# A change to a kernel

A Trainium2 kernel in raw Bass. Each change is traced through the code before it is run; then its result is given, and at the end why.

## The inputs

From the reference program:

~~~python
D_MODEL = 1024
BATCH = 1
SEQ = 2048
DEPTH = 1
DEC_BATCH = 1
DEC_SEQ = 32
PAST_LEN = 512
CHUNK = 64
WINDOW = 128
BAND_CHUNKS = WINDOW // CHUNK
CACHE_WIN = min(WINDOW, PAST_LEN)
HEAD_DIM = 64
N_Q_HEADS = 8
N_KV_HEADS = 2
GQA_GROUP = N_Q_HEADS // N_KV_HEADS
ATT_WIDTH = N_Q_HEADS * HEAD_DIM
KV_WIDTH = N_KV_HEADS * HEAD_DIM
ATT_SCALE = HEAD_DIM ** -0.5
RWKV_HEADS = 8
RWKV_HEAD = 64
RWKV_WIDTH = RWKV_HEADS * RWKV_HEAD
DECAY_LORA = 64
AAA_LORA = 64
GATE_LORA = 128
SHIFT_WIDTH = 3 * RWKV_WIDTH + DECAY_LORA + AAA_LORA + GATE_LORA
SHIFT_SPLITS = (RWKV_WIDTH, 2 * RWKV_WIDTH, 3 * RWKV_WIDTH,
                3 * RWKV_WIDTH + DECAY_LORA, 3 * RWKV_WIDTH + DECAY_LORA + AAA_LORA)
N_BRANCH = 2
GATE_WIDTH = N_BRANCH * D_MODEL
OFF_K = ATT_WIDTH
OFF_V = OFF_K + KV_WIDTH
OFF_RW = OFF_V + KV_WIDTH
OFF_GATE = OFF_RW + SHIFT_WIDTH
IN_WIDTH = OFF_GATE + GATE_WIDTH
D_FF = ((8 * D_MODEL + 3 * 256 - 1) // (3 * 256)) * 256
RMS_EPS = 1e-6
def setup_inputs(seed: int = 0) -> dict:
    key = jax.random.key(seed)
    ks = jax.random.split(key, 32)
    f32 = jnp.float32
    L = DEPTH
    nrm = lambda k, shape, scale: jax.random.normal(k, shape, f32) * scale
    return {
        'x_prompt': nrm(ks[0], (BATCH, SEQ, D_MODEL), 1.0),
        'x_sample': nrm(ks[1], (DEC_BATCH, DEC_SEQ, D_MODEL), 1.0),
        'cache_attn_k': nrm(ks[2], (L, DEC_BATCH, CACHE_WIN, N_KV_HEADS, HEAD_DIM), 1.0),
        'cache_attn_v': nrm(ks[3], (L, DEC_BATCH, CACHE_WIN, N_KV_HEADS, HEAD_DIM), 1.0),
        'state_rwkv': nrm(ks[4], (L, DEC_BATCH, RWKV_HEADS, RWKV_HEAD, RWKV_HEAD), 0.5),
        'state_shift': nrm(ks[5], (L, DEC_BATCH, 1, SHIFT_WIDTH), 1.0),
        'norm1_g': 1.0 + nrm(ks[6], (L, D_MODEL), 0.1),
        'w_in': nrm(ks[7], (L, D_MODEL, IN_WIDTH), D_MODEL ** -0.5),
        'attn_sinks': nrm(ks[8], (L, N_Q_HEADS), 1.0),
        'mu_shift': jax.random.uniform(ks[9], (L, SHIFT_WIDTH), f32),
        'w0': -1.0 + nrm(ks[10], (L, RWKV_WIDTH), 0.5),
        'w2': nrm(ks[11], (L, DECAY_LORA, RWKV_WIDTH), 0.5 * DECAY_LORA ** -0.5),
        'a0': nrm(ks[12], (L, RWKV_WIDTH), 0.1),
        'a2': nrm(ks[13], (L, AAA_LORA, RWKV_WIDTH), 0.5 * AAA_LORA ** -0.5),
        'g2': nrm(ks[14], (L, GATE_LORA, RWKV_WIDTH), GATE_LORA ** -0.5),
        'k_k': 1.0 + nrm(ks[15], (L, RWKV_WIDTH), 0.1),
        'k_a': 1.0 + nrm(ks[16], (L, RWKV_WIDTH), 0.1),
        'r_k': nrm(ks[17], (L, RWKV_HEADS, RWKV_HEAD), 0.1),
        'lnx_g': 1.0 + nrm(ks[18], (L, RWKV_WIDTH), 0.1),
        'lnx_b': nrm(ks[19], (L, RWKV_WIDTH), 0.02),
        'w_branch': nrm(ks[20], (L, N_BRANCH, ATT_WIDTH, D_MODEL), ATT_WIDTH ** -0.5),
        'w_out': nrm(ks[21], (L, D_MODEL, D_MODEL), D_MODEL ** -0.5),
        'norm2_g': 1.0 + nrm(ks[22], (L, D_MODEL), 0.1),
        'w_ffn_gate': nrm(ks[23], (L, D_MODEL, D_FF), D_MODEL ** -0.5),
        'w_ffn_up': nrm(ks[24], (L, D_MODEL, D_FF), D_MODEL ** -0.5),
        'w_ffn_down': nrm(ks[25], (L, D_FF, D_MODEL), D_FF ** -0.5),
        'final_norm_g': 1.0 + nrm(ks[26], (D_MODEL,), 0.1),
    }
def setup_inputs(seed=0):
    import zlib
    import numpy as np
    out = dict(_drawn_inputs(seed))
    spreads = {}
    factors = {'attn_sinks': 8.0, 'lnx_b': 8.0}
    for name, (base, spread) in spreads.items():
        noise = np.random.default_rng([zlib.crc32(name.encode()), seed]).standard_normal(out[name].shape)
        drawn = base * np.exp(spread * noise) if base else spread * noise
        out[name] = __import__('jax').numpy.asarray(drawn.astype(out[name].dtype))
    for name, factor in factors.items():
        out[name] = (out[name] * factor).astype(out[name].dtype)
    return out
~~~

## The kernel

This version passes the check below. Parts that the changes do not touch are left out, as marked.

~~~python
from contextlib import ExitStack
import concourse.bass as bass
from concourse import mybir
F32 = mybir.dt.float32
F32R = mybir.dt.float32r
ALU = mybir.AluOpType
ACT = mybir.ActivationFunctionType
AX = mybir.AxisListType.X
D = 1024
CH = 64
NSAMP = 32
KD = D // 128
# ... lines 13 to 18 left out
BT = 512
NB = 4
MT = BT + NSAMP
# ... lines 22 to 24 left out
PW = BT + CH
# ... lines 26 to 33 left out
SCALE = 64 ** -0.5
EXPM05 = 0.6065306597126334
LN2 = 0.6931471805599453
RMS_EPS = 1e-6
# ... lines 38 to 44 stand in the diff
def tokens(b):
    own = [(slice(0, BT), slice(CH + b * BT, CH + b * BT + BT))]
    return own + [(slice(BT, MT), slice(0, NSAMP))] if b == NB - 1 else own
def down_order(g, first):
# ... lines 49 to 70 left out
        self.quanta, self.tiles, self.units, self.start, self.by = [], [], [], {}, {}
# ... lines 72 to 118 left out
        self.by[stage, b, i] = t
# ... lines 120 to 157 left out
        for first in range(0, KD, per):
# ... lines 159 to 175 left out
def steps(engine, first, sample):
    chs = (0,) if sample else (0, 1)
    def each(*names):
        return [f"{n}{c}" for c in chs for n in names]
    def by(*names):
# ... lines 181 to 189 stand in the diff
            s += [f"{n}0"] + ([] if sample else [f"{n}E1", f"{n}O1"])
            if n in ("pt3", "dt"):
                s += ["svE0", "svO0"] if n == "pt3" else ["svE1", "svO1"] * (not sample)
        return s
# ... lines 194 to 205 stand in the diff
        return ["rwl"]
    if engine == "T2":
        return each("q0", "o1", "sa", "ds", "o2") + ["mean", "var"]
    s = ["s", "vt", "z", "a", "kn", "ptr", "pv", "x", "bo"]
    return s + by("lm", "s1_", "s2_", "s3_") + ["xv0"] + by("s4_", "tok", "s5_") + ["xv1"] * (not sample) + by("s6_", "s7_", "s8_", "lv") + ["g"]
# ... lines 211 to 213 left out
        self.sample, self.first = g == NB * NPAIR, g == 0
        self.chs = (0,) if self.sample else (0, 1)
# ... lines 216 to 221 left out
        self.before = before
        self.when = {}
    def at(self, engine, name):
        return self.base[engine] + (self.names[engine].index(name) + 1)
# ... lines 226 to 229 left out
    def t(self, visit, part=0.0):
        a, z = self.when[visit]
        return a + part * (z - a)
# ... lines 233 to 245 left out
        own = [p for p in pairs if p.b == b]
# ... lines 247 to 250 left out
        for p, after in zip(own, own[1:] + [None]):
# ... lines 252 to 256 left out
        at, open_ = start, {}
# ... lines 258 to 268 left out
def run(*streams):
# ... lines 270 to 274 left out
    while heads:
        head = min(heads, key=lambda x: x[0:2])
# ... lines 277 to 288 left out
def hybrid_layer(nc, x, w, col, mats, loras, kv_cache, st_in, shift_in,
# ... lines 290 to 296 left out
    with ExitStack() as ctx:
        def sem(name):
            return ctx.enter_context(nc.semaphore(name))
# ... lines 300 to 305 left out
        def place(name, shape, at, dt=F32):
            return nc.alloc_sbuf_tensor_at(name, shape, dt, offset=at)
        def new(name, shape, dt=F32):
            at = cursor[0]
            cursor[0] += size(shape)
            return place(name, shape, at, dt)
# ... lines 312 to 320 left out
        fh, fl = planes("fh", 4, at_r4), planes("fl", 4, at_r4 + 16 * MT)
# ... lines 322 to 329 left out
        ath = place("ath", [128, 4, PW], at_q, F32R)
        rwh, atl, rwl = rw_planes("rwh", 0), rw_planes("atl", 4), rw_planes("rwl", 8)
# ... lines 332 to 334 left out
        wh = [new(f"wh{i}", [128, WP], F32R) for i in range(4)]
        wl = [new(f"wl{i}", [128, WP], F32R) for i in range(4)]
        e1, acc, accn, rs = (new(n, [128, MT]) for n in ("e1", "acc", "accn", "rs"))
        cst = new("cst", [128, NCOL])
# ... lines 339 to 345 stand in the diff
        vmask = new("vmask", [128, CH])
        st = new("st", [128, 4, CH])
        pcol = new("pcol", [128, 8])
        sinks = new("sinks", [128, 2, 4])
        mxs = new("mxs", [128, 3, 8])
        at_s = cursor[0]
        kk, zz, aa, bon, cc, pp, ip, kt = (new(n, [128, 4, 128]) for n in "kk_ zz_ aa_ bon cc_ pp_ ip_ kt_".split())
# ... lines 353 to 358 left out
        at_y = cursor[0]
        yd, yo, xd, pt, zl = ([new(f"{n}{c}", [128, 4, CH]) for c in range(2)] for n in ("yd", "yo", "xd", "pt", "zl"))
        assert cursor[0] <= nc.sbuf_usable_end, cursor[0]
        xy = [place(f"xy{c}", [128, 2, 4, CH], at_s + (0, 5)[c] * 2048) for c in range(2)]
        xy4 = [place(f"xyb{c}", [128, 2, 4, CH], at_s + (4, 1)[c] * 2048) for c in range(2)]
        ptb = place("ptb", [128, 4, CH], at_s + 2 * 2048)
        pts = [[pt[0]] * 6, [ptb, pt[1]] * 3]
        sm = place("sm", [128, 2, 4, 128], at_lm - 4096)
# ... lines 367 to 372 stand in the diff
        at_b = at_m + 2 * KD * 4 * MT
        gb = [place(f"gb{i}", [128, 2, BT], at_b + i * 4096) for i in range(2)]
        gb3 = [place(f"gbl{i}", [128, 2, MT], at_b + i * 8 * MT) for i in range(2)]
        nsum, nrs, nt0 = (place(n, [128, MT], at_b + 8192 + i * 4 * MT) for i, n in enumerate(("nsum", "nrs", "nt0")))
# ... lines 377 to 379 left out
        PS = ctx.enter_context(nc.psum_tensor("PS", [128, 8, 512], F32))
        ini, ld, cst_ld = sem("ini"), sem("ld"), sem("cst_ld")
        w_ld = [sem(f"w_ld{i}") for i in range(2)]
        kept_ld, kept_st = ([sem(f"{n}{i}") for i in range(4)] for n in ("kept_ld", "kept_st"))
        hi_done, lo_done = sem("hi_done"), sem("lo_done")
        dense = sem("dense_quanta")
        evac = {"V": sem("dve_evac"), "A": sem("act_evac")}
        xs_a, fix, lmu, lor, gp1, lead_kv = (sem(n) for n in ("xs_act", "xs_first", "lead_mu", "lora_in", "gate_in", "lead_kv"))
        xin_ld = [sem(f"xin_ld{k}") for k in range(KD)]
        xres_ld = [sem(f"xres_ld{k}") for k in range(KD)]
        y_st = [sem(f"y_st{k}") for k in range(KD)]
        y_done = sem("y_done")
        g_st = [sem(f"g_st{k}") for k in range(KD)]
        g_ld = [sem(f"g_ld{i}") for i in range(2)]
        m_sum, m_hi, m_lo = sem("m_sum"), sem("m_hi"), sem("m_lo")
        f_e, f_acc, f_hi, f_lo = sem("f_e"), sem("f_acc"), sem("f_hi"), sem("f_lo")
        f_t = sem("f_tanh")
        h_t, h_hi, h_lo = sem("h_t"), sem("h_hi"), sem("h_lo")
        raw_hi, raw_lo, raw_p, f_s, f_v = sem("raw_hi"), sem("raw_lo"), sem("raw_p"), sem("f_scaled"), sem("f_prod")
        n1_sq, n1_add, n1_ms, n1_rs = sem("n1_sq"), sem("n1_add"), sem("n1_ms"), sem("n1_rs")
# ... lines 400 to 407 stand in the diff
            return plan.by[stage, b, i]
        def freed(t):
            e, n = plan.freed[t.n]
# ... lines 411 to 468 left out
                    return tile("W", b - 1, k).last + {"rawhi": 2.4, "sq": 3.4, "rawlo": 3.6, "add": 4.6}[part]
# ... lines 470 to 483 left out
                    return tile("W", b, k).last + {"sq": 2.4, "add": 3.7}[part]
# ... lines 485 to 493 left out
        def _(sp):
# ... lines 495 to 552 left out
                        t = tile("G", b, i)
# ... lines 554 to 572 left out
            def y_out():
# ... lines 574 to 579 left out
                first = CH + (NB - 1) * BT
# ... lines 581 to 586 left out
            def small():
                yield -100.0
                sp.dma_start(cst[:], col).then_inc(cst_ld, 16)
                for k in range(KD):
# ... lines 591 to 597 stand in the diff
                    sp.dma_start(sinks[half_rows(1 - par), 1, :], col[half_rows(par), cols]).then_inc(ld, 16)
                sp.dma_start(lora[:], loras).then_inc(ld, 16)
                sp.dma_start(kvp[:, :, KS:KS + CH], kv_cache[:, :, CH:2 * CH]).then_inc(ld, 16)
                sp.dma_start(shin[:], shift_in.rearrange("p a w -> p (a w)")).then_inc(ld, 16)
                sp.dma_start(kv_s[:, :, 0:128 - NSAMP], kv_cache[:, :, NSAMP:128]).then_inc(s_out, 16)
                t = tile("A", NB - 1, NRW + 5)
# ... lines 604 to 611 left out
                sp.wait_ge(V2, p.at("V2", "st21"))
# ... lines 613 to 615 left out
                sp.wait_ge(T2, p.at("T2", "o21"))
# ... lines 617 to 619 left out
                sp.wait_ge(V2, p.at("V2", "st20"))
# ... lines 621 to 626 left out
        def _(pe):
            def product():
                for n, (t, p, k) in enumerate(plan.quanta):
                    yield float(n)
                    piece, first = 2 * (n // KD) + p // 4, n == t.q[0]
# ... lines 632 to 638 left out
                    if first and t.n >= 3:
                        pe.wait_ge(*freed(plan.tiles[t.n - 3]))
                        for before in plan.tiles[t.n - 2:t.n]:
                            if before.spread != t.spread:
                                pe.wait_ge(*freed(before))
# ... lines 644 to 656 left out
                    elif t.stage == "Ba":
                        mv = (ath, atl)
                        if t.i == 0 and first:
                            pe.wait_ge(V2, last_pair(b).all("V2"))
                            pe.wait_ge(A2, last_pair(b).all("A2"))
# ... lines 662 to 669 left out
                    else:
                        mv = (fh[b], fl[b])
                        s = t.i // KD
                        if t.stage != "Fd1" and n < tile(t.stage, b, s * KD).q[0] + KD:
                            pe.wait_ge(f_lo, NFF * b + sum(GROUPS[:s]) + k + 1)
# ... lines 675 to 687 left out
            def norms1():
                for u, b in enumerate(USES):
                    yield n1_tag(b, 0, "ms")
                    if b == 0:
                        pe.wait_ge(ld, LDALL)
# ... lines 693 to 697 left out
            def norms2():
                for m, (what, b) in enumerate(SUMS):
# ... lines 700 to 703 left out
                        pe.wait_ge(n1_rs, 2 * len(USES))
                    if what[1:]:
                        pe.matmul(PS[:, 6 + int(what[1]), 0:HT], mat[:, M_ONE], accn[:, share(what, b)],
# ... lines 707 to 712 stand in the diff
                    mm = pe.matmul(PS[dst(c, par), bank_, col_ + CH * j:col_ + CH * j + CH],
                                   lhs(r, j, par), rhs(r, j, par), start=True, stop=True)
                return mm
            def of(t):
# ... lines 717 to 719 left out
            def own(c, par):
                return half_rows(par)
# ... lines 722 to 731 left out
            def front(pr):
                step = Order(pr, "T")
                W, n, b, prev = pr.w, pr.n, pr.b, pr.before
                def flat(t):
                    return t[:].rearrange("p a w -> p (a w)")[:, 0:4 * W]
# ... lines 737 to 739 left out
                if prev:
                    pe.wait_ge(V, prev.all("V"))
                    pe.wait_ge(A, prev.at("A", "gc"))
                pe.wait_ge(*freed(tile("A", b, NRW + 5)))
                if b == NB - 1:
                    pe.wait_ge(*freed(tile("G", b, 2 * KD - 1)))
# ... lines 746 to 752 left out
                mm.then_inc(Tn, 1)
# ... lines 754 to 756 left out
                mm.then_inc(Tn, 1)
# ... lines 758 to 762 left out
                pe.wait_ge(A, pr.at("A", "vt"))
# ... lines 764 to 766 left out
                    a = low_rank(3, slice(64, 128), 0, 12, j)
                step("z")
                z.then_inc(Tn, 1)
# ... lines 770 to 778 stand in the diff
                for c in pr.chs:
                    for j in range(4):
                        mm = pe.transpose(PS[:, 3 + c, 128 * j:128 * j + 128], sm[:, c, j, :], mat[:, M_ID])
                step("ptr")
                mm.then_inc(Tn, 1)
                yield pr.t("PV")
                pe.wait_ge(A, pr.at("A", f"ptr{pr.chs[-1]}"))
# ... lines 786 to 791 left out
                mm.then_inc(Tn, 1)
                pe.wait_ge(V, pr.at("V", "btO"))
                if prev:
                    pe.wait_ge(V2, prev.at("V2", "oc"))
                for j in range(4):
                    for c in pr.chs:
                        mm = tiles(c, own, home, 3 + 3 * c, 0, lambda r, j, par: ra[r, j * n + c, 1, :],
                                   lambda r, j, par: bkk[r, j * n + c, par ^ c, :], j)
# ... lines 800 to 808 stand in the diff
                                   lambda r, j, par: mat[r, M_ID, r], j)
                    step(f"xv{c}")
                    mm.then_inc(Tn, 1)
                yield pr.t("LM")
                pe.wait_ge(V, pr.at("V", "bv"))
                pe.wait_ge(A, pr.at("A", "ath"))
                if prev:
                    pe.wait_ge(V2, prev.at("V2", "oc"))
                    pe.wait_ge(A2, prev.at("A2", "v1"))
                for c in pr.chs:
# ... lines 819 to 825 left out
                    mm.then_inc(Tn, 1)
# ... lines 827 to 831 left out
                for j in range(4):
                    for c in pr.chs:
                        mm = tiles(c, home, own, 5 + 2 * c, 256, of(xd[c]), of(yd[c]), j)
                        if j == 3:
                            step(f"s1_{c}")
                            mm.then_inc(Tn, 1)
                yield pr.t("S2")
                for c in pr.chs:
                    pe.wait_ge(V, pr.at("V", f"lmE{c}"))
                    pe.wait_ge(A, pr.at("A", f"xy2{c}"))
                    if c == 0:
                        pe.wait_ge(G, pr.at("G", "pt10"))
# ... lines 844 to 849 left out
                for j in range(4):
                    for c in pr.chs:
                        mm = tiles(c, own, home, 5 + 2 * c, 0, part(xy[c], 0), of(pts[c][0]), j)
                        if j == 3:
                            step(f"s2_{c}")
                            mm.then_inc(Tn, 1)
                yield pr.t("S3")
                for c in pr.chs:
                    pe.wait_ge(V, pr.at("V", "pt2" + last(c)))
                    pe.wait_ge(A, pr.at("A", f"xy4{c}"))
# ... lines 860 to 933 left out
                for j in range(4):
                    for c in pr.chs:
                        mm = tiles(c, away, own, 5 + 2 * c, 0, lambda r, j, par: lm[c][r, par, j, CH:128],
                                   lambda r, j, par: sv[c][r, j, par, :], j)
                        if j == 3:
                            step(f"lv{c}")
                            mm.then_inc(Tn, 1)
# ... lines 941 to 944 left out
                mm.then_inc(Tn, 1)
                step.end()
            def tail(pr):
                step = Order(pr, "T2")
                W, n, prev = pr.w, pr.n, pr.before
                def flat(t):
                    return t[:].rearrange("p a w -> p (a w)")[:, 0:4 * W]
                b0_, b1_ = 6, 7
                for c in pr.chs:
                    yield pr.t(f"Q{c}")
                    if c:
                        pe.wait_ge(V2, pr.at("V2", "oO0"))
                    elif pr.sample:
                        pe.wait_ge(st_ld, 16)
                    elif prev:
                        pe.wait_ge(V2, prev.at("V2", "st21"))
# ... lines 961 to 963 left out
                    pe.wait_ge(A, pr.at("A", f"zl{pr.chs[-1]}"))
                    for j in range(4):
                        first = tiles(c, own, home, b1_, 0, lambda r, j, par: ra[r, j * n + c, 1, :], of(st), j)
                        mm = tiles(c, own, away, b0_, 0, of(st), lambda r, j, par: ra[r, j * n + c, 0, :], j)
                    step(f"q0{c}")
                    first.then_inc(T2, 1)
                    step(f"o1{c}")
                    mm.then_inc(T2, 1)
                    yield pr.t(f"SA{c}")
                    pe.wait_ge(V2, pr.at("V2", "xO1" if c else "x0"))
# ... lines 974 to 976 left out
                    mm.then_inc(T2, 1)
                    yield pr.t(f"DO{c}")
                    pe.wait_ge(V2, pr.at("V2", f"saO{c}"))
# ... lines 980 to 984 left out
                    mm.then_inc(T2, 1)
                    pe.wait_ge(A2, pr.at("A2", f"o1{c}"))
                    for j in range(4):
                        for par in range(2):
                            mm = pe.matmul(PS[half_rows(1 - par), b0_, CH * j:CH * j + CH], sv[c][:, j, par, :],
                                           lm[c][:, par, j, 0:CH], start=True, stop=True)
# ... lines 991 to 1003 stand in the diff
        def _(act):
            loaded = [None]
            def table(name):
# ... lines 1007 to 1013 left out
            def rounding():
                for h in (2 * u + i for u in plan.fresh for i in range(2)):
# ... lines 1016 to 1023 left out
                    act.activation(wh[h % 4][:], src, ACT.Copy).then_inc(hi_done, 1)
            def shifted():
                for b in range(NB):
                    for i in range(NRW):
                        t = tile("A", b, i)
# ... lines 1029 to 1037 left out
                        act.activation(view(rw[:, i, 0:T], b), product_, ACT.Copy, scale=omu[:, i:i + 1]).then_inc(xs_a, 1)
                        if b >= 2 and i == 0:
                            act.wait_ge(lmu, b - 1)
                        act.activation(lead[b % 2][:, i:i + 1], last, ACT.Copy).then_inc(xs_a, 1)
                        if b == NB - 1:
                            act.activation(shs[:, i:i + 1], PS[:, bank(t) + 1, HT - 1:HT], ACT.Copy).then_inc(xs_a, 1)
                    yield tile("A", b, NRW - 1).last + 4.2
                    act.wait_ge(*freed(tile("A", b, NRW - 1)))
# ... lines 1046 to 1053 left out
                        t = tile("G", b, i)
# ... lines 1055 to 1069 left out
            def ffn():
                for b in range(NB):
                    T = width(b)
                    for j in range(NFF):
# ... lines 1074 to 1092 left out
                        act.activation(fh[b][:, k, 0:T], acc[:, 0:T], ACT.Copy).then_inc(f_hi, 1)
                        if b == NB - 1 and j == NFF - 1:
                            log_table()
            def raw_first():
                for k in range(KD):
                    yield n1_tag(0, k, "rawhi")
                    act.wait_ge(xin_ld[k], loads(0))
                    act.activation(mh[0][:, k, :], xin[:, k, 0:BT], ACT.Copy, scale=cst[:, C_N1 + k:C_N1 + k + 1]).then_inc(raw_hi, 1)
            def norm1():
                for u, b in enumerate(USES):
                    bb = min(b, NB - 1)
                    T = width(bb)
                    for k in range(KD):
                        if b == NB:
                            yield n1_tag(b, k, "rawhi")
                            act.wait_ge(*freed(tile("W", bb, k)))
# ... lines 1109 to 1117 left out
                            act.wait_ge(*freed(tile("W", bb, k)))
# ... lines 1119 to 1121 left out
                                act.wait_ge(s, p.all(e))
                        if k >= 3:
                            act.wait_ge(n1_add, (KD - 1) * u + k - 2)
                        out = nsum if k == 0 else nt[k % 2]
                        act.activation(out[:, 0:T], src, ACT.Square).then_inc(n1_sq, 1)
                    yield n1_tag(b, 0, "ln")
                    act.wait_ge(n1_ms, u + 1)
                    log_table()
                    act.activation(view(nrs[:, 0:T], bb), sums(bb, 6), ACT.Ln, bias=bias[:, 0:1], scale=1.0 / D).then_inc(n1_rs, 1)
                    yield n1_tag(b, 0, "ex")
                    act.wait_ge(n1_rs, 2 * u + 1)
                    act.activation(nrs[:, 0:T], nrs[:, 0:T], ACT.Exp, scale=-0.5).then_inc(n1_rs, 1)
                    for k in range(KD) if b < NB else ():
                        yield n1_tag(b, k, "hi")
# ... lines 1136 to 1138 left out
                        act.activation(hh[bb][:, k, 0:T], nt[k % 2][:, 0:T], ACT.Copy).then_inc(h_hi, 1)
            def norm2(which):
                sq = [acc, e1]
                for m in which:
                    what, b = SUMS[m]
                    own = share(what, b)
                    for k in range(KD):
# ... lines 1146 to 1149 left out
                                act.wait_ge(*freed(tile("A", 0, NRAW - 1)))
                        else:
                            act.wait_ge(*freed(tile("W", b, k) if what == "N" else final(what, b, k)))
# ... lines 1153 to 1163 left out
                        act.activation(out[:, own], xres[b][:, k, own], ACT.Square).then_inc(n2_sq, 1)
# ... lines 1165 to 1177 left out
                    for k in range(KD) if what[0] != "F" else ():
# ... lines 1179 to 1181 left out
                        act.activation(hh[b][:, k, own], ring[k % 7][:, own], ACT.Copy).then_inc(h_hi, 1)
# ... lines 1183 to 1188 left out
            def front(pr):
                step = Order(pr, "A")
                W, n, b = pr.w, pr.n, pr.b
                def v4(t):
                    return t[:].rearrange("p a w -> p (a w)")[:, 0:4 * W]
                def go(name, out, in_, func, **kw):
# ... lines 1195 to 1205 stand in the diff
                    for j in range(4):
                        tanh_table()
                        go(f"{name}{j}", v4(out)[:, W * j:W * j + W], PS[:, bank_, W * j:W * j + W], ACT.Tanh,
                           scale=0.5, bias=half0[:, j:j + 1])
                yield pr.t("KG", 0.12)
                act.wait_ge(V, pr.at("V", "msk" if pr.sample or pr.first else f"sub{pr.chs[-1]}"))
# ... lines 1212 to 1215 left out
                act.wait_ge(V, pr.at("V", "n1"))
                log_table()
                go("n2", v4(pp), v4(pp), ACT.Ln, scale=2.0 ** 20)
                act.wait_ge(A, pr.at("A", "n2"))
                go("n3", v4(pp), v4(pp), ACT.Exp, scale=-0.5, bias=bias[:, 2:3])
                yield pr.t("KG", 0.6)
                act.wait_ge(G, pr.at("G", "cm"))
                go("pm", v4(zz), v4(zz), ACT.Exp, scale=-0.5 * EXPM05)
                act.wait_ge(G, pr.at("G", "kkn"))
                go("p", v4(pp), v4(cc), ACT.Exp, scale=-0.5 * EXPM05)
                go("ip", v4(ip), v4(cc), ACT.Exp, scale=0.5 * EXPM05)
                yield pr.t("PTR", 0.3)
                act.wait_ge(Tn, pr.at("T", "ptr"))
# ... lines 1229 to 1234 stand in the diff
                   PS[:, 5, 0:256 * n].rearrange("p (c a w) -> p a c w", c=n, a=4), ACT.Copy)
                def flat2(t):
                    return t[:].rearrange("p k a w -> p (k a w)")
                def fl_(t):
                    return t[:].rearrange("p a w -> p (a w)")
                def copies(name, st_, out, bank_, width_):
                    for c in pr.chs:
                        act.wait_ge(Tn, pr.at("T", f"{st_}{c}"))
# ... lines 1243 to 1259 left out
                act.wait_ge(Tn, pr.at("T", "g"))
                go("gc", gg[:, 0:n], PS[:, 3, 0:4 * W].rearrange("p (a c w) -> p c a w", a=4, c=n), ACT.Copy, scale=0.5)
                step.end()
            def tail(pr):
                step = Order(pr, "A2")
                W = pr.w
                def fl(t):
                    return t[:].rearrange("p a w -> p (a w)")[:, 0:4 * W]
                def v4(t):
                    return fl(t).rearrange("p (a w) -> p a w", a=4)
                def go(name, out, in_, func, **kw):
                    step(name)
                    act.activation(out, in_, func, **kw).then_inc(A2, 1)
                for c in pr.chs:
                    yield pr.t(f"Q{c}", 0.5)
# ... lines 1275 to 1283 stand in the diff
                go("v1", fl(oo), PS[:, 7, 0:4 * W], ACT.Ln, bias=bias[:, 1:2], scale=1.0 / 64)
                act.wait_ge(A2, pr.at("A2", "v1"))
                go("v2", fl(oo), fl(oo), ACT.Exp, scale=-0.5)
                yield pr.t("VAR", 0.8)
                act.wait_ge(V2, pr.at("V2", "gate"))
# ... lines 1289 to 1295 left out
        def _(pool):
            def leads():
                for b in range(NB):
                    yield Q["A", b] + 2.2
                    if b:
# ... lines 1301 to 1304 left out
                        pool.wait_ge(T2, last_pair(b - 1).all("T2"))
# ... lines 1306 to 1314 left out
            def front(pr):
                step = Order(pr, "G")
                W, n, b = pr.w, pr.n, pr.b
                def own(name):
                    pool.wait_ge(G, pr.at("G", name))
                def v4(t):
                    return t[:].rearrange("p a w -> p (a w)")[:, 0:4 * W].rearrange("p (a w) -> p a w", a=4)
                def tt_(name, out, a, bb_, op):
                    step(name)
                    pool.tensor_tensor(out, a, bb_, op).then_inc(G, 1)
# ... lines 1325 to 1327 left out
                pool.wait_ge(Tn, pr.at("T", "s"))
# ... lines 1329 to 1332 left out
                pool.wait_ge(V, pr.at("V", "scan"))
# ... lines 1334 to 1370 left out
        def _(dve):
# ... lines 1372 to 1413 left out
            def projections():
                for b in range(NB):
                    for i in range(NRW):
                        t = tile("A", b, i)
# ... lines 1418 to 1437 left out
                    if b:
# ... lines 1439 to 1441 left out
                        first = rw[:, :, 0:1].rearrange("p a w -> p (a w)")
                        dve.tensor_tensor(first, first, leadmu[:], ALU.add).then_inc(fix, 1)
                        if b == NB - 1:
                            first = rw[:, :, BT:BT + 1].rearrange("p a w -> p (a w)")
# ... lines 1446 to 1451 left out
                        t = tile("A", b, NRW + i)
# ... lines 1453 to 1456 left out
                            dve.tensor_copy(view(q[:, i, 0:T], b), psv(t)).then_inc(evac["V"], 1)
# ... lines 1458 to 1461 left out
                            dve.tensor_copy(kvp[:, i - 4, CH:KS], psv(t)).then_inc(evac["V"], 1)
# ... lines 1463 to 1504 left out
                        t = tile("W", b, k)
# ... lines 1506 to 1531 left out
                            dve.sem_inc(evac["V"], 1)
# ... lines 1533 to 1550 left out
                dve.tensor_tensor(view(e1[:, 0:T], b), psv(t), r, ALU.mult).then_inc(evac["V"], 1)
# ... lines 1552 to 1561 left out
                dve.tensor_tensor(view(acc[:, 0:T], b), psv(u), r, ALU.mult).then_inc(evac["V"], 1)
# ... lines 1563 to 1603 left out
            def norm2(which):
                sq = [acc, e1]
                for m in which:
# ... lines 1607 to 1614 left out
                    for k in range(KD):
# ... lines 1616 to 1621 left out
                        first, gain = (KD * N1[b], C_N1) if what == "X" else (KD * N2[b], C_N2)
# ... lines 1623 to 1631 left out
            def front(pr):
                step = Order(pr, "V")
                W, n, b = pr.w, pr.n, pr.b
                def own(name):
                    dve.wait_ge(V, pr.at("V", name))
                def fl_(t):
                    return t[:].rearrange("p a w -> p (a w)")[:, 0:4 * W]
                def v4(t):
                    return fl_(t).rearrange("p (a w) -> p a w", a=4)
# ... lines 1641 to 1648 left out
                def tt_(name, out, a, bb_, op):
                    step(name)
                    dve.tensor_tensor(out, a, bb_, op).then_inc(V, 1)
# ... lines 1652 to 1665 left out
                dve.wait_ge(Tn, pr.at("T", "s"))
                for c in pr.chs:
                    lo, hi = (0, CH + NSAMP) if pr.sample else (CH, 128) if pr.first and c == 0 else (0, 128)
                    step(f"mx{c}")
                    dve.tensor_reduce(m0[:, 4 * c:4 * c + 4], q4(3 + c, 128)[:, :, lo:hi], AX, ALU.max).then_inc(V, 1)
# ... lines 1671 to 1673 left out
                for c in pr.chs:
                    stt_(f"sub{c}", sm[:, c], q4(3 + c, 128), SCALE,
                         m0[:, 4 * c:4 * c + 4].unsqueeze(2).to_broadcast([128, 4, 128]), ALU.mult, ALU.subtract)
                if pr.first or pr.sample:
                    own(f"sub{pr.chs[-1]}")
                    step("msk")
# ... lines 1680 to 1685 stand in the diff
                dve.wait_ge(A, pr.at("A", "z3"))
                ts_("zp", fl_(zz), fl_(zz), 1.0, ALU.add)
                vm = vmask[:].unsqueeze(1).to_broadcast([128, 4, CH])
                own("zp")
# ... lines 1690 to 1696 left out
                dve.wait_ge(A, pr.at("A", "es"))
# ... lines 1698 to 1701 left out
                own("den")
                step("rec")
                dve.reciprocal(m2_, m2_).then_inc(V, 1)
                own("rec")
# ... lines 1706 to 1713 stand in the diff
                stt_("kt2", v4(kt), v4(kt), 1.0, xs(4), ALU.add, ALU.mult)
                if pr.sample:
                    own("kt2")
                    tt_("ktm", v4(kt), v4(kt), vm, ALU.mult)
                yield pr.t("KG", 0.75)
                dve.wait_ge(G, pr.at("G", "kkn"))
# ... lines 1720 to 1724 left out
                dve.wait_ge(A, pr.at("A", "ip"))
                if pr.before:
                    dve.wait_ge(T2, pr.before.at("T2", f"o1{pr.before.chs[-1]}"))
# ... lines 1728 to 1732 left out
                if pr.before:
                    dve.wait_ge(V2, pr.before.at("V2", f"st2{pr.before.chs[-1]}"))
                step("pc")
                dve.tensor_copy(pcol[:, 0:4 * n], v8(pp)[:, :, CH - 1]).then_inc(V, 1)
# ... lines 1737 to 1743 left out
                for par in range(2):
                    yield pr.t("PTR", 0.4 + 0.4 * par)
                    r = half_rows(par)
                    dve.wait_ge(Tn, pr.at("T", "ptr"))
                    tt_("bt" + "EO"[par], slots(r, par), both(aa, r), both(ip, r), ALU.mult)
                for par in range(2):
                    yield pr.t("PV", 0.2 + 0.4 * par)
                    r = half_rows(par)
                    tt_("kt" + "EO"[par], slots(r, 1 - par), both(kt, r), both(ip, r), ALU.mult)
                yield pr.t("PV", 0.8)
                dve.wait_ge(A, pr.at("A", "ath"))
# ... lines 1755 to 1760 stand in the diff
                dve.wait_ge(Tn, pr.at("T", "x"))
                if pr.before:
                    dve.wait_ge(V2, pr.before.at("V2", "on"))
# ... lines 1764 to 1766 left out
                dve.wait_ge(Tn, pr.at("T", "bo"))
# ... lines 1768 to 1770 left out
                if pr.before:
                    dve.wait_ge(G2, pr.before.all("G2"))
                def masked(c, par):
                    tt_("lm" + "EO"[par] + str(c), lm[c][:, par], q4(4 + 2 * c + par, 128), mrep(M_LM, 4), ALU.mult)
                for c in pr.chs:
                    dve.wait_ge(Tn, pr.at("T", f"lm{c}"))
# ... lines 1777 to 1796 left out
                def grow(name, st_, bank_, k, src, dst):
                    for c in pr.chs:
                        dve.wait_ge(Tn, pr.at("T", f"{st_}{c}"))
# ... lines 1800 to 1827 left out
            def tail(pr):
                step = Order(pr, "V2")
                W, n = pr.w, pr.n
                def own(name):
                    dve.wait_ge(V2, pr.at("V2", name))
                def fl_(t):
                    return t[:].rearrange("p a w -> p (a w)")[:, 0:4 * W]
                def v4(t):
                    return fl_(t).rearrange("p (a w) -> p a w", a=4)
# ... lines 1837 to 1840 left out
                def tt_(name, out, a, bb_, op0):
                    step(name)
                    dve.tensor_tensor(out, a, bb_, op0).then_inc(V2, 1)
                b0_, b1_ = 6, 7
                def state(c):
                    dve.wait_ge(T2, pr.at("T2", f"ds{c}"))
# ... lines 1847 to 1850 left out
                def output(c):
                    dve.wait_ge(T2, pr.at("T2", f"o2{c}"))
# ... lines 1853 to 1856 left out
                for c in pr.chs:
                    yield pr.t(f"Q{c}", 0.25)
                    dve.wait_ge(T2, pr.at("T2", f"q0{c}"))
                    dve.wait_ge(A, pr.at("A", f"zl{c}"))
# ... lines 1861 to 1866 left out
                    dve.wait_ge(T2, pr.at("T2", f"sa{c}"))
                    for par, name in enumerate(("E", "O")):
                        r = home(c, par)
                        step(f"sa{name}{c}")
                        dve.tensor_copy(sv[c][r, :, par, :], q8(b1_, r)).then_inc(V2, 1)
# ... lines 1872 to 1882 stand in the diff
                own("on")
                tt_("lg", v4(op), v4(op), cv(cst, C_LG, 4, W), ALU.mult)
                own("lg")
                dve.wait_ge(G, pr.at("G", "lb"))
                tt_("ob", fl_(op), fl_(op), fl_(bon), ALU.add)
                own("ob")
                dve.wait_ge(A, pr.at("A", "gc"))
# ... lines 1890 to 1910 left out
def kernel(**inputs):
# ... lines 1912 to 1934 left out
    first = 0
# ... lines 1936 to 1953 left out
    mats = np.zeros((128, NMAT, 128), f32)
# ... lines 1955 to 1989 left out
~~~

## The check

Each version is built for the chip and then run in the instruction-level simulator with its race detector on. The run must end, and the outputs must be finite and agree with the reference within bounds. A version can fail by a data race, a semaphore race, a deadlock, NaN or inf, wrong values, a read of memory that it has not written, or a refusal by the build. The simulator fills memory that was never written with NaN and refuses most reads of bytes that still belong to an earlier tile. The race detector takes semaphore waits and drains, with what follows from them, as order. Queue order serves between TensorE's matmuls and transposes, except in the row-tile case below; on another engine it does not order a compute instruction's write after an earlier compute instruction's read, whatever the distance. It also counts as data races, when nothing orders them, two engines on one PSUM bank and 32-partition quadrant, reads included; two matmuls from different row tiles of one tiling mode into one bank and quadrant; and two Pool instructions in which different Q7 cores both read or both write the same 16 partitions, the cores being counted from each operand's start partition. A wait on an engine's compute instruction covers its earlier compute instructions. Most reads of SBUF or PSUM bytes last written under another tensor's name are refused, padding included.

## Change 1, to the kernel above

~~~diff
--- before.py
+++ after.py
@@ -38,7 +38,7 @@
 GN_EPS = 64e-5
 C_MU, C_W0, C_A0, C_KK, C_KA, C_RK, C_LG, C_LB = 0, 14, 18, 22, 26, 30, 34, 38
 C_N1, C_N2, C_NF, C_SINK, NCOL = 42, 50, 58, 66, 70
-M_ID, M_ONE, M_HEAD, M_LM, M_YD, M_XD, M_MEAN, NMAT = 0, 1, 2, 3, 4, 5, 6, 7
+M_ID, M_ONE, M_LM, M_YD, M_XD, M_HEAD, M_MEAN, NMAT = 0, 1, 2, 3, 4, 5, 6, 7
 NEG = -1e30
 def width(b):
     return MT if b == NB - 1 else BT
@@ -181,9 +181,9 @@
         return [f"{n}{c}" for n in names for c in chs]
     if engine == "V":
         s = by("mx") + ["mx2"] + by("sub") + ["msk"] * (first or sample) + ["sk"]
-        s += ["n1", "zp"] + ["lwm"] * sample + ["scan", "sum", "den", "rec", "pn", "kt1", "kt2"] + ["ktm"] * sample
+        s += ["ksl", "n1", "zp"] + ["lwm"] * sample + ["scan", "sum", "den", "rec", "pn", "kt1", "kt2"] + ["ktm"] * sample
         s += ["bb"] + ["bbm"] * sample
-        s += ["at", "rt", "pc", "btE", "btO", "ktE", "ktO", "atl", "xd0"] + ["xd1"] * (not sample) + ["bv"]
+        s += ["at", "rt", "pc", "btE", "btO", "ktE", "ktO", "atl", "bl", "xd0"] + ["xd1"] * (not sample) + ["bv"]
         s += each("lmO", "ydE", "ydO") + ["pt1E1", "pt1O1"] * (not sample) + each("lmE")
         s += ["yoE1", "yoO1"] * (not sample)
         for n in ("pt2", "pt3", "dt", "rr", "tt"):
@@ -194,12 +194,12 @@
     if engine == "V2":
         s = ["x0", "saE0", "saO0"] + (["st10", "st20", "oE0", "oO0", "xE1", "xO1", "saE1", "saO1"] if not sample else [])
         c = chs[-1]
-        return s + [f"oE{c}", f"oO{c}", f"st1{c}", f"st2{c}", "oc", "on", "lg", "ob", "gate"]
+        return s + [f"oE{c}", f"oO{c}", f"st1{c}", f"st2{c}", "ml", "oc", "sq", "vl", "on", "lg", "ob", "gate"]
     if engine == "A":
-        s = ["ksq", "vt", "z0", "z1", "z2", "z3", "a0", "a1", "a2", "a3", "ex", "es", "n2", "n3", "pm", "p", "ip"]
-        return s + by("ptr") + ["ath"] + by("xy2", "xy4", "x8", "tok", "d", "g", "h", "zl") + ["gc"]
+        s = ["ksq", "vt", "ksh", "z0", "z1", "z2", "z3", "a0", "a1", "a2", "a3", "ex", "es", "n2", "n3", "pm", "p", "ip"]
+        return s + by("ptr") + ["bh", "ath"] + by("xy2", "xy4", "x8", "tok", "d", "g", "h", "zl") + ["gc"]
     if engine == "A2":
-        return each("o1") + ["osq", "v1", "v2", "rwh"]
+        return each("o1") + ["mh", "vh", "v1", "v2", "rwh"]
     if engine == "G":
         return ["kk", "cm", "kkn", "bo1", "bo2", "pt10", "yoE0", "yoO0", "lb"]
     if engine == "G2":
@@ -339,7 +339,8 @@
         omu, leadmu, shmu, shin, shs = (new(n, [128, NRW]) for n in ("omu", "leadmu", "shmu", "shin", "shs"))
         lead = [new(f"lead{i}", [128, NRW]) for i in range(2)]
         hw0, ha0, hka = (new(n, [128, 4]) for n in ("hw0", "ha0", "hka"))
-        mat = new("mat", [128, M_MEAN, 128])
+        mat = new("mat", [128, M_HEAD, 128])
+        head = new("head", [128, 128], F32R)
         lora = new("lora", [128, 2, 512])
         bias = new("bias", [128, 4])
         scanm = new("scanm", [128, 8, CH])
@@ -367,6 +368,9 @@
         ptk = place("ptk", [128, 2, 4, 128], at_s)
         both_lm = place("both_lm", [128, 2, 2, 4, 128], at_lm)
         vtk, gg = both_lm[:, :, 0, 0:2, CH:128], both_lm[:, :, 1, :, CH:128]
+        cch, pph = (place(f"{n}h", [128, 4, 128], at_s + i * 2048, F32R) for n, i in (("cc", 4), ("pp", 5)))
+        ktl, ccl = (place(f"{n}l", [128, 4, 128], at_s + i * 2048, F32R) for n, i in (("kt", 7), ("cc", 4)))
+        oph, yol, ool = (place(n, [128, 4, 128], at_y + i * 2048, F32R) for n, i in (("oph", 0), ("yol", 1), ("ool", 2)))
         op, oo = place("op", [128, 4, 128], at_y), place("oo", [128, 4, 128], at_y + 4096)
         at_m = (at_s + 511) // 512 * 512
         mh, ml = planes("mh", KD, at_m), planes("ml", KD, at_m + KD * 4 * MT)
@@ -400,8 +404,9 @@
         n2_sq, n2_add, n2_ms, n2_rs = sem("n2_sq"), sem("n2_add"), sem("n2_ms"), sem("n2_rs")
         V, A, G, Tn = sem("dve_front"), sem("act_front"), sem("pool_front"), sem("pe_front")
         V2, A2, G2, T2 = sem("dve_tail"), sem("act_tail"), sem("pool_tail"), sem("pe_tail")
+        head_in = sem("head_in")
         stp_out, st_ld, s_out = sem("stp_out"), sem("st_ld"), sem("s_out")
-        LDALL = 16 * 7
+        LDALL = 16 * 8
         NINI = 11
         block = ctx.enter_context(nc.Block())
         def tile(stage, b, i):
@@ -591,7 +596,8 @@
                     yield -99.0 + 0.5 * k
                     sp.dma_start(xin[:, k, 0:BT], x[:, k, CH:CH + BT]).then_inc(xin_ld[k], 16)
                 yield -93.0
-                sp.dma_start(mat[:], mats[:, 0:M_MEAN]).then_inc(ld, 16)
+                sp.dma_start(mat[:], mats[:, 0:M_HEAD]).then_inc(ld, 16)
+                sp.dma_start(kt[:, 0, :], mats[:, M_HEAD]).then_inc(ld, 16)
                 cols = slice(C_SINK, C_SINK + 4)
                 sp.dma_start(sinks[:, 0, :], col[:, cols]).then_inc(ld, 16)
                 for par in range(2):
@@ -707,6 +713,9 @@
                                   start=True, stop=True).then_inc(n2_ms, 1)
                     else:
                         norm_sum(b, accn, 7).then_inc(n2_ms, 1)
+            def head_sum(bank_, n, hi, lo):
+                pe.matmul(PS[:, bank_, 0:n], head[:], hi[:].rearrange("p a w -> p (a w)")[:, 0:n], start=True, stop=False)
+                return pe.matmul(PS[:, bank_, 0:n], head[:], lo[:].rearrange("p a w -> p (a w)")[:, 0:n], start=False, stop=True)
             def tiles(c, src, dst, bank_, col_, lhs, rhs, j):
                 for par in range(2):
                     r = src(c, par)
@@ -770,9 +779,11 @@
                 step("a")
                 a.then_inc(Tn, 1)
                 yield pr.t("KG")
-                pe.wait_ge(V, pr.at("V", f"sub{pr.chs[-1]}"))
+                pe.wait_ge(V, pr.at("V", "ksl"))
+                if pr.first:
+                    pe.wait_ge(head_in, 1)
                 step("kn")
-                pe.matmul(PS[:, 4, 0:4 * W], mat[:, M_HEAD], flat(pp), start=True, stop=True).then_inc(Tn, 1)
+                head_sum(4, 4 * W, cch, ktl).then_inc(Tn, 1)
                 yield pr.t("PTR")
                 pe.wait_ge(V, pr.at("V", "pn"))
                 pe.wait_ge(A, pr.at("A", "a3"))
@@ -800,9 +811,9 @@
                 step("x")
                 mm.then_inc(Tn, 1)
                 yield pr.t("BO")
-                pe.wait_ge(G, pr.at("G", "bo2"))
+                pe.wait_ge(V, pr.at("V", "bl"))
                 step("bo")
-                pe.matmul(PS[:, 4, 0:4 * W], mat[:, M_HEAD], flat(cc), start=True, stop=True).then_inc(Tn, 1)
+                head_sum(4, 4 * W, pph, ccl).then_inc(Tn, 1)
                 def values(c):
                     for j in range(4):
                         mm = tiles(c, own, away, 3, 0, lambda r, j, par: xsl(8 + j, r, CH * c, CH * c + CH),
@@ -991,13 +1002,13 @@
                     step(f"o2{c}")
                     mm.then_inc(T2, 1)
                 yield pr.t("MEAN")
-                pe.wait_ge(V2, pr.at("V2", f"oO{pr.chs[-1]}"))
+                pe.wait_ge(V2, pr.at("V2", "ml"))
                 step("mean")
-                pe.matmul(PS[:, b0_, 0:4 * W], mat[:, M_HEAD], flat(oo), start=True, stop=True).then_inc(T2, 1)
+                head_sum(b0_, 4 * W, oph, yol).then_inc(T2, 1)
                 yield pr.t("VAR")
-                pe.wait_ge(A2, pr.at("A2", "osq"))
+                pe.wait_ge(V2, pr.at("V2", "vl"))
                 step("var")
-                pe.matmul(PS[:, b1_, 0:4 * W], mat[:, M_HEAD], flat(oo), start=True, stop=True).then_inc(T2, 1)
+                head_sum(b1_, 4 * W, yol, ool).then_inc(T2, 1)
                 step.end()
             run(product(), fronts(), tails(), norms1(), norms2())
         @block.scalar
@@ -1195,11 +1206,16 @@
                     step(name)
                     act.activation(out, in_, func, **kw).then_inc(A, 1)
                 yield pr.t("S", 0.3)
+                if pr.first:
+                    act.wait_ge(ld, LDALL)
+                    act.activation(head[:], kt[:, 0, :], ACT.Copy).then_inc(head_in, 1)
                 act.wait_ge(G, pr.at("G", "kk"))
                 go("ksq", v4(pp), v4(kk), ACT.Square)
                 yield pr.t("S", 0.5)
                 act.wait_ge(Tn, pr.at("T", "vt"))
                 go("vt", vtk[:, 0:n], PS[:, 5, 0:128 * n].rearrange("p (c k w) -> p c k w", c=n, k=2), ACT.Copy)
+                act.wait_ge(A, pr.at("A", "ksq"))
+                go("ksh", v4(cch), v4(pp), ACT.Copy)
                 yield pr.t("ZA", 0.3)
                 for name, bank_, out, half0 in (("z", 5, zz, hw0), ("a", 3, aa, ha0)):
                     act.wait_ge(Tn, pr.at("T", name))
@@ -1229,6 +1245,10 @@
                 act.wait_ge(V, pr.at("V", "at"))
                 for c in pr.chs:
                     go(f"ptr{c}", ptk[:, c].rearrange("p a w -> p (a w)"), PS[:, 3 + c, :], ACT.Copy)
+                yield pr.t("PTR", 0.8)
+                act.wait_ge(G, pr.at("G", "bo2"))
+                act.wait_ge(V, pr.at("V", "pc"))
+                go("bh", v4(pph), v4(cc), ACT.Copy)
                 yield pr.t("PV", 0.4)
                 act.wait_ge(Tn, pr.at("T", "pv"))
                 go("ath", ath[:, :, pr.c0:pr.c0 + W].rearrange("p a (c w) -> p a c w", c=n),
@@ -1275,9 +1295,12 @@
                     act.wait_ge(T2, pr.at("T2", f"o1{c}"))
                     go(f"o1{c}", v4(op)[:, :, CH * c:CH * c + CH],
                        PS[:, 6, 0:256].rearrange("p (a w) -> p a w", a=4), ACT.Copy)
+                yield pr.t(f"DO{pr.chs[-1]}", 0.6)
+                act.wait_ge(V2, pr.at("V2", f"oO{pr.chs[-1]}"))
+                go("mh", fl(oph), fl(oo), ACT.Copy)
                 yield pr.t("MEAN", 0.6)
                 act.wait_ge(V2, pr.at("V2", "oc"))
-                go("osq", fl(oo), fl(op), ACT.Square)
+                go("vh", fl(yol), fl(op), ACT.Square)
                 yield pr.t("VAR", 0.2)
                 act.wait_ge(T2, pr.at("T2", "var"))
                 log_table()
@@ -1680,6 +1703,11 @@
                     lo, hi = (CH + NSAMP, 128) if pr.sample else (0, CH)
                     dve.memset(sm[:, 0, :, lo:hi], NEG).then_inc(V, 1)
                 tt_("sk", c4(m1), sink, c4(m0), ALU.subtract)
+                yield pr.t("ZA", 0.2)
+                dve.wait_ge(A, pr.at("A", "ksh"))
+                if pr.before:
+                    dve.wait_ge(G, pr.before.at("G", "lb"))
+                tt_("ksl", fl_(ktl), fl_(pp), fl_(cch), ALU.subtract)
                 yield pr.t("KG", 0.1)
                 dve.wait_ge(Tn, pr.at("T", "kn"))
                 ts_("n1", fl_(pp), ps(4), 1e-24, ALU.max)
@@ -1706,8 +1734,6 @@
                 tt_("pn", heads(smn), heads(smn), m2_.unsqueeze(2).to_broadcast([128, 4 * n, 128]), ALU.mult)
                 yield pr.t("KG", 0.6)
                 dve.wait_ge(A, pr.at("A", "a3"))
-                if pr.before:
-                    dve.wait_ge(G, pr.before.at("G", "lb"))
                 stt_("kt1", v4(kt), v4(aa), -1.0, cv(hka, 0, 4, W), ALU.add, ALU.mult)
                 yield pr.t("KG", 0.68)
                 own("kt1")
@@ -1755,6 +1781,9 @@
                 tt_("atl", atl[:, :, pr.c0:pr.c0 + W].rearrange("p a (c w) -> p a c w", c=n),
                     PS[:, 5, 0:256 * n].rearrange("p (c a w) -> p a c w", c=n, a=4),
                     ath[:, :, pr.c0:pr.c0 + W].rearrange("p a (c w) -> p a c w", c=n), ALU.subtract)
+                yield pr.t("PV", 0.9)
+                dve.wait_ge(A, pr.at("A", "bh"))
+                tt_("bl", fl_(ccl), fl_(cc), fl_(pph), ALU.subtract)
                 def q8(bank_, r=slice(0, 128), c0=0, width_=CH):
                     return PS[r, bank_, c0:c0 + 4 * width_].rearrange("p (a w) -> p a w", a=4)
                 yield pr.t("BO", 0.2)
@@ -1872,11 +1901,18 @@
                     yield pr.t(f"DO{c}", 0.25)
                     for what in (output, state) if c == pr.chs[-1] else (state, output):
                         what(c)
+                dve.wait_ge(A2, pr.at("A2", "mh"))
+                tt_("ml", fl_(yol), fl_(oo), fl_(oph), ALU.subtract)
                 yield pr.t("MEAN", 0.25)
                 dve.wait_ge(T2, pr.at("T2", "mean"))
                 step("oc")
                 dve.scalar_tensor_tensor(out=fl_(op), in0=PS[:, b0_, 0:4 * W], scalar=-1.0 / 64, in1=fl_(oo),
                                          op0=ALU.mult, op1=ALU.add).then_inc(V2, 1)
+                own("oc")
+                tt_("sq", fl_(oo), fl_(op), fl_(op), ALU.mult)
+                dve.wait_ge(A2, pr.at("A2", "vh"))
+                own("sq")
+                tt_("vl", fl_(ool), fl_(oo), fl_(yol), ALU.subtract)
                 yield pr.t("VAR", 0.5)
                 dve.wait_ge(A2, pr.at("A2", "v2"))
                 tt_("on", fl_(op), fl_(op), fl_(oo), ALU.mult)
~~~

### Trace

1. The diff, hunk by hunk.
- Constants: M_LM, M_YD, M_XD become 2, 3, 4, M_HEAD becomes 5; M_MEAN stays 6.
- Step names: V gains ksl, bl; V2 gains ml, sq, vl; A gains ksh, bh; A2 gets mh, vh in place of osq.
- SBUF: `mat` shrinks to M_HEAD matrices, `head` (F32R) is new.
- Aliases: cch, pph, ktl, ccl over the slots of cc, pp, kt, cc; oph, yol, ool at at_y + 0, 2048, 4096.
- Semaphores: head_in is new; LDALL becomes 16*8.
- SP: `mat` loads 5 matrices; a new DMA puts M_HEAD into `kt[:, 0, :]`.
- PE: head_sum replaces four single matmuls (kn, bo, mean, var) on PSUM banks 4, 4, 6, 7.
- Act: head copy, ksh, bh, mh, vh. DVE: ksl, bl, ml, sq, vl; the wait on the previous lb moves to ksl.

2. Counts. Increments on `ld` now: mat, kt, sinks[:,0], two in the par loop, lora, kvp, shin = 8 DMAs, so 128 = LDALL. SBUF: mat was 6*512 B and is 5*512 B, head adds 512 B; the sum is unchanged. `mats[:, 0:5]` holds ID, ONE, LM, YD, XD; every printed use of `mat` names M_ID, M_ONE or M_LM, all below 5. No index is out of range there.

3. Step order on A: ksq, vt, ksh, z..., ptr, bh, ath matches the issue order. V: sk, ksl, n1 matches, as does atl, bl, xd0. V2: after the last state come ml, oc, sq, vl, on. A2: o1, mh, vh, v1, v2. The name lists and the code agree.

4. kn. Could cch be written while its bytes are still in use? Slot 4 is cc and also xyb0 of the previous pair. ksh follows `act.wait_ge(G, ... "kk")` and `act.wait_ge(Tn, ... "vt")`. PE began this front after `pe.wait_ge(V, prev.all("V"))` and A's gc, and matmuls complete in program order as the Trainium skill's TensorE page states, so old readers of slot 4 on V, A and PE are done. ksl reads pp and cch after ksh and writes ktl in slot 7; the moved wait on G's previous lb stands before it. kt1 rewrites slot 7 after n1's wait for kn. Scan rewrites cc after the same wait. This one closes.

5. PSUM accumulation in head_sum: start=True then start=False with the same region, adjacent on PE, 4*W up to 512 fp32 columns, one bank. No other start falls between the two. Both operands are F32R, written by engines under those names. Legal.

6. bo. bh writes pph (slot 5) from cc after bo2 and V's pc; pc is the last V read of pp printed (`v8(pp)`). bl waits for bh and writes ccl over cc in place at equal positions; PE waits for bl. xy1 (slot 5) and xyb0 (slot 4) are refilled later by Act; do these follow PE's bo read? They wait for s1_/s2_ style PE steps, which come after bo in the T list. Closed by PE order.

7. Tail. mh writes oph over op (at_y + 0) after oO of the last chunk, whose inputs were in op. ml writes yol (2048..4096), PE sums oph and yol. oc rewrites op after mean. vh writes yol after oc, hence after mean. sq rewrites oo, and own("sq") precedes vl, which writes ool in place. v1 writes oo after var. Could the next front's yo0, yo1 (bytes 2048..4096) be written before var has read yol? On V they follow the wait for prev "on", which follows v2, v1 and var. Pool's yoE0 wait is among left-out lines; undecided there.

8. The staging of head. The new line is `sp.dma_start(kt[:, 0, :], mats[:, M_HEAD]).then_inc(ld, 16)`, issued after `yield -93.0` with no wait. Bytes: kt is the eighth of the [128,4,128] tensors from at_s, so kt[:,0,:] is at_s+14336 to at_s+14848. Who else owns these bytes early? `at_m = (at_s + 511) // 512 * 512` and `mh ... = planes("mh", KD, at_m)`. Eight planes of BT floats are 16384 B from at_m; plane 7 is at_m+14336 to at_m+16384. With planes of MT floats (2176 B), plane 6 is at_m+13056 to 15232. With at_m at most 511 above at_s, either layout overlaps kt[:,0,:].

9. Is mh used before the first pair's front? raw_first does `act.activation(mh[0][:, k, :], xin[:, k, 0:BT], ACT.Copy, ...)` for k = 0, 1, ..., 7 at n1_tag(0, k, "rawhi"), with only `act.wait_ge(xin_ld[k], loads(0))`. For k=0 and k=3 the bytes lie in slots 0 and 3 and clash with nothing new. For k=7 the wait is xin_ld[7], incremented by a DMA issued before the kt DMA. The kt DMA increments only ld. The Trainium skill's DMA page says that DMAs through one queue are not ordered by issue; only the completion semaphore orders, and here the other transfer's semaphore says nothing about this one.

10. Might a later wait rescue it? The new `act.wait_ge(ld, LDALL)` stands in front(pr) for pr.first, at "S" 0.3, after block 0's raw projections, which consume mh[0]. It comes after the mh[0] write, so it cannot order the DMA before that write. PE's `pe.wait_ge(ld, LDALL)` in norms1 sits at "ms" and binds PE, not this Act write; PE also reads mh[0] as moving data. Two unordered writers of the same bytes remain: DMA under kt, Act under mh[0]. An unprinted earlier ld wait on Act would be a way out of the race.

11. Even with such an order the value does not survive: if Act writes plane 7 after the DMA, `act.activation(head[:], kt[:, 0, :], ACT.Copy)` reads bytes last written under mh's name, which is refused. If the DMA lands later, the mh[0] data for k=7 is spoiled before or during PE's reads.

12. Weighing: the race at mh[0] k=7 against the kt DMA holds on every schedule from the printed lines, and is met in the opening microseconds. The refused read of kt depends on the landing order and comes later. The rounding splits themselves look sound. The forecast is a data race, with a refused read second.

Verdict before the run: it fails with a data race (chance of passing: 6 in 100).

### Result

The version failed with a data race.

~~~text
RaceCondition: Single-core race (core 0)
WRITE(mh_146) without proper synchronization with prior op WRITE(kt__110) that updates ld to 32, but this WRITE only waited on ld >= 0. The prior op is SDMA packets on HWDGE queue of SP (qSPDynamicHW) engines 0,1,2,3,4,5,6,7,8,9,10,11,12,13,14,15 (#14 on engine 0).
Prior Instruction I-176 :  SP DMACopy out=[dt.float32@kt__110_set:[[512, 128], [1, 128]]] in=[dt.float32@mats_set+640:[[896, 128], [1, 128]]] queue=qSPDynamicHW mode=Copy oob_is_err=True cce_op=AluOpType.bypass single_packet=False ant_dge_precooked=True  update:S[ld]+=16
Current Instruction I-28405 : ACT Activation wait:S[xin_ld6]>=16 out=[dt.float32r@mh_146_set+3072:[[4096, 128], [1, 512]]] in=[dt.float32@xin_53_set+3264:[[4352, 128], [1, 512]], 0, dt.float32@cst_82_set+48:[[70, 128], [1, 1]], 0] func=ActivationFunctionType.Copy  update:S[raw_hi]++1
~~~

## Trying a fix

Steps 8 to 10 found it. In the message, `mh_146_set+3072` is plane 6 (6 × 512), behind only `xin_ld6`; `kt__110` is the prior DMA, which takes `ld` to 32. The staging needs bytes idle until Act copies them: columns from `BT` of `xin` serve.

~~~diff
--- before.py
+++ after.py
@@ -598,5 +598,5 @@
                 yield -93.0
                 sp.dma_start(mat[:], mats[:, 0:M_HEAD]).then_inc(ld, 16)
-                sp.dma_start(kt[:, 0, :], mats[:, M_HEAD]).then_inc(ld, 16)
+                sp.dma_start(xin[:, :, BT:BT + 16], mats[:, M_HEAD].rearrange("p (a w) -> p a w", a=KD)).then_inc(ld, 16)
                 cols = slice(C_SINK, C_SINK + 4)
                 sp.dma_start(sinks[:, 0, :], col[:, cols]).then_inc(ld, 16)
@@ -1138,4 +1138,7 @@
                     yield n1_tag(b, 0, "ln")
                     act.wait_ge(n1_ms, u + 1)
+                    if b == 0:
+                        act.wait_ge(ld, LDALL)
+                        act.activation(head[:].rearrange("p (a w) -> p a w", a=KD), xin[:, :, BT:BT + 16], ACT.Copy).then_inc(head_in, 1)
                     log_table()
                     act.activation(view(nrs[:, 0:T], bb), sums(bb, 6), ACT.Ln, bias=bias[:, 0:1], scale=1.0 / D).then_inc(n1_rs, 1)
@@ -1207,7 +1210,4 @@
                     act.activation(out, in_, func, **kw).then_inc(A, 1)
                 yield pr.t("S", 0.3)
-                if pr.first:
-                    act.wait_ge(ld, LDALL)
-                    act.activation(head[:], kt[:, 0, :], ACT.Copy).then_inc(head_in, 1)
                 act.wait_ge(G, pr.at("G", "kk"))
                 go("ksq", v4(pp), v4(kk), ACT.Square)
~~~

Block 0 loads only columns 0 to 511 of each `xin` plane, so 8 × 16 spare columns hold the matrix without touching `mh`. Copying before block 0's `Ln` puts the read ahead of `n1_rs`, and likely ahead of every reload. `LDALL` stays 128 and no SBUF is added. The risks are a left-out alias of `xin` and a tail hazard such as Pool's `yoE0`, hidden so far; a pass is more likely than not. Chance of passing: 68 in 100.

The patched version passed the check.

The pass confirms the spare `xin` columns and the new place of the copy. It is a cure: no copy into `mh` now meets the staged matrix. Act waits for `LDALL` in `norm1` instead of the first `front`, and no part of the change is given up. That no alias of `xin` reaches those columns before the copy and that the reload comes later were guesses at left-out lines. The patched version was not run on a chip.

## Why change 1 failed

The check's rule decides it: an engine's write is ordered after a DMA's write only by semaphore waits and drains, with what follows from them; the Trainium skill's DMA page has the kernel author wait on the DMA's completion semaphore. Before the change M_HEAD stayed in `mat`, a tensor of its own outside the scratch from `at_s` on.

A chip would give wrong values. A late DMA spoils `mh[0]`; an early one is overwritten before `front(pr)` copies kt into `head`, spoiling every head sum. Neither was run.

The trace in hindsight. The forecast was right, and steps 8 to 10 found the cause. Step 12's race at k = 7 stands, but it misses the reported pair, which is k = 6; step 8 had weighed plane 6 only in a layout of MT floats, while the message shows rows of 4096 floats, that is BT per plane. Plane 7 covers the rest of the staged row, by the same arithmetic. That plane 6 meets the staged row means that `at_m` lies above `at_s`, so step 9 is wrong to put planes 0 and 3 in slots 0 and 3 alone: they reach into slots 1 and 4, though they still miss the staged row. The message settles step 10's doubt about an unprinted `ld` wait on Act. Step 7 left Pool's `yoE0` wait undecided, on left-out lines; the patched version keeps that code and passes. Step 11's second fault, the read of kt under mh's name, is gone there, since the copy reads `xin`.

To carry over. When a load is staged in a scratch tensor that shares bytes with others, list every other tensor over those bytes, rounding of the base included. Check that each of their accesses by a compute engine is ordered before the load is issued or after it has completed, by semaphore waits and drains or what follows from them, and that no access writes between the load and the read of the staged value.
